# A change to a kernel

A Trainium2 kernel in raw Bass. Each change is traced through the code before it is run; then its result is given, and at the end why.

## The inputs

From the reference program:

~~~python
D_MODEL = 1024
BATCH = 1
SEQ = 256
DEPTH = 2
HEAD_DIM = 64
ROPE_THETA = 10000.0
EPS = 1e-6
Q_BLOCK = 128
A_HEADS = 4
MOBA_BLOCK = 256
MOBA_TOPK = 3
B_HEADS = 8
B_KV_HEADS = 2
WINDOW = 128
C_HEADS = 4
C_HALF = HEAD_DIM // 2
N_BRANCH = 3
D_FF = 2816
CONV_W = 3
A_W = A_HEADS * HEAD_DIM
B_QW = B_HEADS * HEAD_DIM
B_KVW = B_KV_HEADS * HEAD_DIM
C_W = C_HEADS * HEAD_DIM
IN_SIZES = (A_W, A_W, A_W, B_QW, B_KVW, B_KVW, C_W, C_W, C_W, N_BRANCH * D_MODEL)
IN_COLS = sum(IN_SIZES)
SPLIT_POINTS = tuple(np.cumsum(IN_SIZES)[:-1].tolist())
RWKV_HEADS = 8
RWKV_HEAD_DIM = 64
RWKV_WIDTH = RWKV_HEADS * RWKV_HEAD_DIM
DECAY_LORA = 64
AAA_LORA = 64
GATE_LORA = 128
RWKV_GN_EPS = 64e-5
RWKV_COLS = 3 * RWKV_WIDTH + DECAY_LORA + AAA_LORA + GATE_LORA
CONF_WIDTH = 256
CONF_CONV_WIDTH = 31
CONF_COLS = 2 * CONF_WIDTH
SHORT_WIDTH = 256
SHORT_CONV_WIDTH = 3
SHORT_COLS = 3 * SHORT_WIDTH
N_BRANCHES = 3
GATE_COLS = N_BRANCHES * D_MODEL
N_EXPERTS = 8
TOP_K = 2
def setup_inputs(seed=0):
    out = dict(first_inputs(seed))
    for name, value in second_inputs(seed + 1).items():
        if name != "x":
            out[name + "_2"] = value
    return out
def setup_inputs(seed=0):
    import zlib
    import numpy as np
    out = dict(_drawn_inputs(seed))
    spreads = {}
    factors = {'qn_a': 7.883,
     'kn_a': 8.0,
     'qn_b': 8.0,
     'kn_b': 8.0,
     'sinks': 7.046,
     'qn_c': 3.396,
     'kn_c': 3.256,
     'subln': 3.274,
     'conv_b': 4.725,
     'rwkv_w2_2': 8.0,
     'rwkv_a0_2': 5.546,
     'rwkv_k_k_2': 43.535,
     'rwkv_k_a_2': 7.489,
     'rwkv_ln_g_2': 30.483,
     'rwkv_ln_b_2': 29.517,
     'conf_dw_b_2': 5.206,
     'conf_ln_g_2': 21.696,
     'conf_ln_b_2': 23.408}
    for name, (base, spread) in spreads.items():
        noise = np.random.default_rng([zlib.crc32(name.encode()), seed]).standard_normal(out[name].shape)
        drawn = base * np.exp(spread * noise) if base else spread * noise
        out[name] = __import__('jax').numpy.asarray(drawn.astype(out[name].dtype))
    for name, factor in factors.items():
        out[name] = (out[name] * factor).astype(out[name].dtype)
    return out
~~~

## The kernel

This version passes the check below. Parts that the changes do not touch are left out, as marked.

~~~python
from contextlib import ExitStack
import numpy as np
import concourse.bass as bass
from concourse import mybir
F32 = mybir.dt.float32
F32R = mybir.dt.float32r
ALU = mybir.AluOpType
ACT = mybir.ActivationFunctionType
AX = mybir.AxisListType
P = 128
SEQ = 256
TB = SEQ // P
D = 1024
KT = D // P
DEPTH = 2
FF = 2816
FJ = FF // 256
# ... lines 18 to 20 left out
HD = 64
# ... lines 22 to 30 left out
N_IN1 = 21
N_PROJ = 4
N_OUT = 4
# ... lines 34 to 38 left out
FFN_0 = MIX2_0 + MIX2
# ... lines 40 to 47 left out
def ffn_order():
    order = []
    for j in range(FJ):
        order += [("gate", j), ("up", j)]
        if j:
            order.append(("down", j - 1))
    return order + [("down", FJ - 1)]
def moe_order():
    order = []
# ... lines 57 to 63 left out
FFN_UNIT = {key: n for n, key in enumerate(ffn_order())}
class Rotation:
    def __init__(self, early, late, turnover):
        self.at = [i % early if i < turnover else (i - turnover) % late for i in range(FFN)]
# ... lines 68 to 90 left out
        self.at, self.size = {}, 0
    def add(self, name, width):
        self.at[name] = (self.size, width)
# ... lines 94 to 117 left out
        self.now, self.steps, self.kind, self.start = 0, {}, "once", 0
    def done(self, *key):
        key = self._named(key)
        self.now += 1
        self.steps[key] = (self.kind, self.now - self.start)
        return self.sem, 1
    def _value(self, kind, n, lag=0):
# ... lines 125 to 132 left out
    def of(self, *key):
        last = self._named(key)
        key = last if last in self.steps or last in self.known else key
        return self.sem, self._value(*(self.steps.get(key) or self.known.get(key, ("once", 1))))
# ... lines 137 to 143 left out
        self.kind, self.start = "turn", self.now
# ... lines 145 to 149 left out
        self.kind, self.start = "after", self.now
        self.where["turn"], self.where["last"] = self.where["turns"], True
def emit(nc, known, stream, par_d, cst_d, rows_d, x_d, out_d, n_stages):
# ... lines 153 to 155 left out
    with ctx:
# ... lines 157 to 168 left out
        xT = sb("xT", KT * SEQ)
        xT_at = nc.sbuf_base - 4 * KT * SEQ
        gates = sb("gates", 24 * SEQ)
        gates_at = nc.sbuf_base - 4 * 24 * SEQ
        yT = sb("yT", KT * SEQ)
        yT_at = nc.sbuf_base - 4 * KT * SEQ
        small = sb("small", 512)
        mh = sb("minus_half", 1)
        Z = sb("Z", 21504)
        z_at = nc.sbuf_base - 4 * 21504
        def rounded(name, at, width, base=None):
            return nc.alloc_sbuf_tensor_at(name, [P, width], F32R, offset=(z_at if base is None else base) + 4 * at)[:, :]
# ... lines 181 to 186 stand in the diff
        in_hi = rounded("in_hi", 17408, 2 * UNIT)
        ring_lo = rounded("ring_lo", 0, RING * UNIT, ring_at)
        x1_hi, x1_lo = (rounded(n, a, KT * SEQ, base).rearrange("p (k n) -> p k n", k=KT)
                        for n, a, base in (("x1_hi", 0, xT_at), ("x1_lo", 10368, None)))
        mix_hi = rounded("mix_hi", 6144, SPLIT * UNIT)
        first_hi = rounded("first_hi", 0, UNIT)
        gates_lo = rounded("gates_lo", 0, 24 * SEQ, gates_at).rearrange("p (k n) -> p k n", k=24)
        sum_hi = x1_hi
        aside_lo = rounded("aside_lo", 13312, 2 * UNIT)
        out_hi = [rounded(f"out_hi{n}", at, UNIT, base) for n, (at, base) in
                  enumerate(((19456, None), (17408, None), (4096, None), (0, yT_at)))]
# ... lines 198 to 201 left out
        banks = [ctx.enter_context(nc.psum_tensor(f"bank{i}", [P, 512], F32))[:, :] for i in range(8)]
# ... lines 203 to 217 left out
        T = steps("matmul_done")
        A = steps("scalar_done")
        V = steps("vector_done")
# ... lines 221 to 252 left out
            return s_moe_slot[b], e * (16 * MOE_SLOT.uses[b]) + 16 * MOE_SLOT.nth(i)
        def moe_part(w, i):
            b = MOE_PART.at[i]
            if b < SPLIT:
                return w[:, b * UNIT:(b + 1) * UNIT]
# ... lines 258 to 265 stand in the diff
        QK_PAIRS = [(0, 2), (2, 2), (4, 2), (6, 2), (8, 1), (9, 2), (11, 2)]
        JOBS = []
        for h in range(4):
            JOBS.append(("a", h, h // 2, 64 * (h % 2), h // 2, 2 + h // 2, 64 * (h % 2), 64, h * 64))
        for h in range(8):
# ... lines 271 to 279 left out
        PAIR_OF = {c + j: i for i, (c, m) in enumerate(QK_PAIRS) for j in range(m)}
# ... lines 281 to 292 left out
        def norm_cols(i):
            c, m = QK_PAIRS[i]
            return slice(norm_at(c), norm_at(c) + m * TB * tile_heads(c))
        def attention_schedule():
            out, step_at = [], [2 * k for k in STEP_IN]
            def step(half):
# ... lines 299 to 441 left out
        def _(sp):
# ... lines 443 to 459 left out
            for u in range(n_main):
                if HOME[u] in HOME[:u]:
                    user = max(w for w in range(u) if HOME[w] == HOME[u])
                    split = any(f <= user < f + FFN for f in ffn_starts)
                    sp.wait_ge(*(V.of("lo", user) if split else T.of("unit", user)))
# ... lines 465 to 523 left out
        def _(pe):
            where["last"] = False
            mm = nc.tensor.matmul
# ... lines 527 to 537 left out
            def first_unit(src, tag, l, ready, cleared, u, w, x, ahead, weights=None):
                def product(tb, ks):
                    return tokens_split(banks[3], w, x, (tb,), ready=lambda k: V.of("x_lo", tag, l, tb, k), ks=ks,
# ... lines 541 to 547 left out
                turn_block(src, tag, l, 1, ready[1], lambda k: V.of("x_lo", tag, l, 0, k | 1))
                if not ahead and not weights:
                    pe.wait_ge(*V.of("lo", u))
                product(0, range(ahead, KT))
                product(1, range(KT)).then_inc(*T.done("unit", u))
# ... lines 553 to 559 left out
            def features(bank, w, c, ks):
                wv = w.rearrange("p (k n) -> p k n", k=KT)
                for k in ks:
                    r = mm(bank[:, c * SEQ:(c + 1) * SEQ], wv[:, k, c * P:(c + 1) * P], xk[:, k, :],
                           start=(k == 0), stop=(k == KT - 1))
                return r
            def features_split(bank, w, x, halves=(0, 1)):
                for c in halves:
                    for k in range(KT):
                        at = slice(k * 256 + c * P, k * 256 + (c + 1) * P)
                        for a, b in ((0, 0), (0, 1), (1, 0)):
# ... lines 571 to 576 stand in the diff
                    for k in ks:
                        if weights:
                            pe.wait_ge(*weights(k))
                        if ready:
                            pe.wait_ge(*ready(k))
                        for a, b in ((0, 0), (0, 1), (1, 0)):
                            r = mm(bank[:, tb * SEQ:(tb + 1) * SEQ], x[b][:, k, tb * P:(tb + 1) * P],
                                   w[a][:, k * 256:(k + 1) * 256], start=(k == 0 and a == b), stop=(k == KT - 1 and a == 1))
                return r
            def ffn_parts(n):
                return (part(w_hi, n), part(w_lo, n)), (x_hi, x_lo)
            def rows_split(j, n, key):
                last = j == FJ - 1
                order = [(c, tb, half) for c in range(2) for tb in range(TB) for half in range(2)]
                if last:
                    order = [(c, tb, half) for tb in range(TB) for half in range(2) for c in range(2)]
                for c, tb, half in order:
                    for a, b in ((h_hi, w_hi), (h_lo, w_hi), (h_hi, w_lo)):
                        r = mm(banks[2 * tb + half], a[:, j % 2, c, tb * P:(tb + 1) * P],
# ... lines 596 to 601 left out
            def project(l, blk, splits, u0, last_ready, bank_free=None, last_turned=None):
# ... lines 603 to 606 left out
                for n, (c, b) in enumerate(BRANCHES[blk]):
                    bank = banks[4 + n % 4]
# ... lines 609 to 629 left out
            def project_out(l, blk, u0):
# ... lines 631 to 633 left out
                for n, c, tb, half in steps:
# ... lines 635 to 643 left out
                    if (c, tb, half) == (1, 1, 1):
                        r.then_inc(*T.done("unit", u))
# ... lines 646 to 648 left out
            def block1(l):
# ... lines 650 to 655 left out
                def half(n, c):
# ... lines 657 to 665 left out
                    if c:
                        r.then_inc(*T.done("unit", u))
                    if (n, c) == (1, 1):
                        turn_first("b1", l)
                for kind, n in SCHED:
# ... lines 671 to 700 left out
                    elif kind == "score":
# ... lines 702 to 710 left out
                        for late in range(2):
                            for bank, (br, h, ot, ob, qt, kt, base, kk_, vc) in zip(score_banks(n), PAIRS[n]):
                                q = qk[base:base + kk_, qt * SEQ:(qt + 1) * SEQ]
                                k = qk[base:base + kk_, kt * SEQ:(kt + 1) * SEQ]
                                if late:
                                    mm(bank[:, 128:384], q[:, 128:256], k, start=True, stop=True).then_inc(*T.done("score", l, n))
# ... lines 717 to 728 left out
                    elif kind == "value" and values_in(n):
# ... lines 730 to 732 left out
                        for late in range(2):
                            for j in range(2):
                                br, h, ot, ob, qt, kt, base, kk_, vc = PAIRS[n][j] if br_pairs(n) else PAIRS[n - 1 + j][1]
                                dst, turned = banks[3][ob:ob + HD, 0:SEQ], probTs[turned_to(n)][:, j * 384:(j + 1) * 384]
                                if late:
                                    mm(dst[:, 128:256], vtm[:, 1, vc:vc + HD], turned[:, 256:384], start=False, stop=True)\
                                        .then_inc(*T.done("value", l, n))
                                else:
                                    mm(dst, vtm[:, 0, vc:vc + HD], turned[:, 0:256], start=True, stop=False)
                for i in range(2):
# ... lines 743 to 745 left out
                    r = mm(banks[0][:, i * SEQ:(i + 1) * SEQ], ct("ones64"), cs[:, i * SEQ:(i + 1) * SEQ],
                           start=True, stop=True)
                r.then_inc(*T.done("csum", l))
                pe.wait_ge(*A.of("in1", l, N_IN1 - 1))
                pe.wait_ge(*A.of("y", l, 5))
                project(l, "b1", (2, 4, 2), u0 + N_IN1, lambda: pe.wait_ge(*V.of("cnormed", l)))
                project_out(l, "b1", u0 + N_IN1 + N_PROJ)
                f0 = u0 + N_IN1 + N_PROJ + N_OUT
                first_unit(wides["f1"], "f1", l, [V.of("normed", "f1", l, tb) for tb in range(TB)], V.of("x_out", "b1", l, 1),
                           f0, *ffn_parts(0), 6)
                for (kind, j), n in FFN_UNIT.items():
                    u = f0 + n
                    if n == 0:
                        continue
                    pe.wait_ge(*V.of("lo", u))
                    if kind == "down":
# ... lines 762 to 770 stand in the diff
                        turn_first("f1", l)
                        T.same(("gate", l, 0), ("first", "f1", l))
                T.same(("rows", "f1", l, 1, 1), ("unit", u))
            def swiglu():
                first_unit(xr, "f2", 0, [V.of("x1", 0, tb) for tb in range(TB)], V.of("lnres", "ln1", 0, 1), FFN_0, *ffn_parts(0), KT)
                for (kind, j), n in FFN_UNIT.items():
                    u = FFN_0 + n
                    if n == 0:
                        continue
                    pe.wait_ge(*V.of("lo", u))
                    if kind == "down":
# ... lines 782 to 790 stand in the diff
                        turn_first("f2", 0)
                        T.same(("dense_gate", 0), ("first", "f2", 0))
                T.same(("rows", "f2", 0, 1, 1), ("unit", u))
            def rwkv(l, fill, conformer):
                tc = nc.tensor
                def heads_and_chunks(hs):
                    return [(h, slice(64 * c, 64 * c + 64)) for h in hs for c in range(2)]
                fill(START_FILL[0])
                pe.wait_ge(*A.of("tanh", l))
                for x in range(2):
                    for t in range(4):
                        r = mm(banks[2 * x + t // 2][:, (t % 2) * SEQ:(t % 2 + 1) * SEQ],
# ... lines 803 to 808 left out
                for i in range(2):
                    mm(banks[i], ct("ones64"), flat(t3)[:, i * 512:(i + 1) * 512], start=True, stop=True)\
# ... lines 811 to 836 left out
                for p in range(TB):
# ... lines 838 to 894 left out
                    for cc in range(2):
# ... lines 896 to 904 left out
                        for t in range(4):
                            dst = banks[0][ch, t * P:(t + 1) * P]
# ... lines 907 to 920 left out
                        for t in range(4):
                            dst, two = banks[3][:, t * P:(t + 1) * P], slice(t * P, (t + 1) * P)
# ... lines 923 to 925 left out
                        for t in range(4):
                            dst = banks[2][ch, t * P:(t + 1) * P]
# ... lines 928 to 939 left out
            def mixer(l, u0):
# ... lines 941 to 946 left out
                def quarter(n, q):
# ... lines 948 to 952 left out
                    if q == 3:
                        r.then_inc(*T.done("unit", u))
                for n in range(1, 7):
# ... lines 956 to 961 left out
                    features_split(banks[4 + n % 4], (part(mix_hi, n), slot_lo(u0 + n)), (x_hi, x_lo))\
                        .then_inc(*T.done("unit", u0 + n))
# ... lines 964 to 966 left out
                def conformer(step):
                    bank = banks[4 + fill.next_unit() % 4]
# ... lines 969 to 977 left out
                    r.then_inc(*T.done(("confmean", "confvar")[step], l))
# ... lines 979 to 1008 left out
            if n_stages == 4:
# ... lines 1010 to 1015 left out
                mm(three[:, 2, :], ct("ones"), sel[:, 1, 0:8], start=False, stop=True).then_inc(*T.done("places"))
# ... lines 1017 to 1028 left out
                def turn(n, peeled, last=False):
                    where["turn"] = n
                    def up(kind, j):
# ... lines 1032 to 1051 left out
                    def down(j):
# ... lines 1053 to 1057 left out
                        order = [(c, half) for c in range(2) for half in range(2)]
                        if last and j == FJ - 1:
                            order = [(c, half) for half in range(2) for c in range(2)]
# ... lines 1061 to 1118 left out
        def _(sc):
            where["last"] = False
            act_ = nc.scalar.activation
            def xT_out(tag, l, gain):
                for k in (0, 1, 4, 5):
                    sc.wait_ge(*T.of("turned", tag, l, 1, k | 1))
                    src = turn_bank(k)[:, (k % 2) * SEQ:(k % 2 + 1) * SEQ]
                    act_(xk[:, k, :], src, ACT.Copy, scale=pr(gain, k) if gain else 1.0)\
                        .then_inc(*A.done("xT", tag, l))
            def x_block_out(tb, k):
                sc.wait_ge(*T.of("turned", "f2", 1, tb, k | 1))
                at = slice(tb * P, (tb + 1) * P)
                src = turn_bank(k).rearrange("p (c n) -> p c n", c=2)[:, :, at]
                act_(xk[:, k:k + 2, at], src, ACT.Copy).then_inc(*A.done("x_block", tb, k))
            def x_hi_out(tag, l, tb, gain, dst=x_hi, ks=range(KT)):
                for k in ks:
                    at = slice(tb * P, (tb + 1) * P)
# ... lines 1136 to 1138 left out
                    if gain:
                        act_(dst[:, k, at], src[:, k % 2, :], ACT.Copy, scale=pr(gain, k)).then_inc(*A.done("x_hi", tag, l, tb, k))
                    elif k % 2:
                        act_(dst[:, k - 1:k + 1, at], src, ACT.Copy).then_inc(*A.done("x_hi", tag, l, tb, k))
            def tokens_out(tag, l, u):
                sc.wait_ge(*T.of("unit", u))
                act_(first_tokens, banks[3], ACT.Copy).then_inc(*A.done("first_tokens", tag, l))
            def out_split(o0, n, free):
# ... lines 1147 to 1149 left out
                act_(out_hi[n], slot(o0 + n), ACT.Copy).then_inc(*A.done("hi", o0 + n))
            def sum_split(blk, l, n):
                sc.wait_ge(*V.of("merged", blk, l, 8 + n))
                at = 8 * BRANCHES[blk][0][1] + 2 * n
                act_(sum_hi[:, 2 * n:2 * n + 2, :], gk[:, at:at + 2, :], ACT.Copy).then_inc(*A.done("sum_hi", blk, l, n))
            def ffn_split(f0, n):
                sc.wait_ge(*loaded(f0 + n))
                if n >= SPLIT:
# ... lines 1158 to 1172 stand in the diff
                act_(junk[:, at], xr[:, tb, at], ACT.Square, accum_out=sm(f"ss{tag}", 4)[:, 2 * tb + half:2 * tb + half + 1])\
                    .then_inc(*A.done("ss", tag, l, tb, half))
                if half:
                    sc.wait_ge(*A.last())
            def block1(l):
                u0 = l * LAYER1
                def split(n):
                    if n < N_IN1:
                        sc.wait_ge(*loaded(u0 + n))
                        if n >= 3:
                            sc.wait_ge(*T.of("unit", u0 + n - 2))
                        act_(in_half(n) if n else first_hi, slot(u0 + n), ACT.Copy).then_inc(*A.done("hi", u0 + n))
                if l:
                    sc.wait_ge(*T.of("unit", u0 - SPLIT))
                    split(0)
                    sc.wait_ge(*T.of("unit", u0 - 2))
# ... lines 1189 to 1193 left out
                    x_hi_out("b1", l, 0, f"attn_norm{l}", x1_hi, range(2, KT))
                    x_hi_out("b1", l, 1, f"attn_norm{l}", x1_hi)
                else:
# ... lines 1197 to 1202 left out
                    for q in range(4):
                        at = slice(q * 512, (q + 1) * 512)
                        act_(first_hi[:, at], slot(u0)[:, at], ACT.Copy).then_inc(*A.done("hi", u0, q))
                    x_hi_out("b1", l, 1, f"attn_norm{l}", x1_hi)
                    split(1)
                def unit(n):
                    u = u0 + n
                    bank = banks[4 + n % 2] if n else banks[2]
                    sc.wait_ge(*(T.of("unit", u) if n else T.of("first", "b1", l)))
# ... lines 1212 to 1217 left out
                    elif n == 5:
                        act_(qk[:, 8 * SEQ:9 * SEQ], bank[:, 0:SEQ], ACT.Copy, scale=pr(f"q_gain{l}", 8)).then_inc(*A.done("q8", l))
                        act_(squares[:, 8 * SEQ:9 * SEQ], bank[:, 0:SEQ], ACT.Square).then_inc(*A.done("square", l, 8))
                        act_(vb_rows, bank[:, SEQ:2 * SEQ], ACT.Copy).then_inc(*A.done("in1", l, n))
                    elif n < 9:
                        c = QK_TILES[2 * n]
                        act_(squares[:, c * SEQ:(c + 2) * SEQ], bank, ACT.Square).then_inc(*A.done("square", l, c + 1))
# ... lines 1225 to 1230 left out
                for kind, n in SCHED:
# ... lines 1232 to 1271 left out
                    elif kind == "turn":
# ... lines 1273 to 1276 left out
                        if br_pairs(n):
                            act_(to[:, 0:512], banks[2], ACT.Copy).then_inc(*A.done("probT", l, n))
                            for j in range(2):
                                act_(to[:, (4 + j) * P:(5 + j) * P], turned_late(n, j), ACT.Copy)\
                                    .then_inc(*A.done("probT", l, n))
                        else:
                            act_(to[:, (n % 2) * 384:(n % 2 + 1) * 384], banks[2][:, 0:384], ACT.Copy).then_inc(*A.done("probT", l, n))
                    elif kind == "value" and values_in(n):
                        ot = PAIRS[n][0][2]
                        sc.wait_ge(*T.of("value", l, n))
                        act_(yk[:, ot, :], banks[3][:, 0:SEQ], ACT.Copy).then_inc(*A.done("y", l, ot))
                unit(N_IN1 - 1)
                sc.wait_ge(*T.of("csum", l))
                act_(rs[:, 0, :], banks[0], ACT.Sqrt, bias=sm("rms_eps", 1), scale=1.0 / HD).then_inc(*A.done("crms", l))
                o0 = u0 + N_IN1 + N_PROJ
# ... lines 1292 to 1298 left out
                ffn_split(u0 + N_IN1 + N_PROJ + N_OUT, 0)
                for half in range(2):
                    rms_sum("f1", l, 0, half, V.of("x_out", "b1", l, 0, half))
                ffn_split(u0 + N_IN1 + N_PROJ + N_OUT, 1)
                rms_sum("f1", l, 1, 0, V.of("x_out", "b1", l, 1, 0))
                x_hi_out("f1", l, 0, f"mlp_norm{l}", ks=range(2))
                rms_sum("f1", l, 1, 1, V.of("x_out", "b1", l, 1, 1))
                x_hi_out("f1", l, 0, f"mlp_norm{l}", ks=range(2, KT))
                x_hi_out("f1", l, 1, f"mlp_norm{l}")
                def evacuate(kind, j):
# ... lines 1309 to 1315 stand in the diff
                    if j == 0:
# ... lines 1317 to 1323 stand in the diff
                        sc.wait_ge(*V.of("conv", "gate", l, j))
                        act_(act[:, j % 2, :], flat(cg[:, j % 2, :, :]), ACT.Silu).then_inc(*A.done("silu1", l, j))
                with_splits("f1", l, u0 + N_IN1 + N_PROJ + N_OUT, evacuate)
# ... lines 1327 to 1336 stand in the diff
                sc.wait_ge(*A.last())
                act_(lnjunk, xr[:, tb, :], ACT.Square, bias=sm("negmean", 2)[:, tb:tb + 1],
                     accum_out=sm("lnsq", 2)[:, tb:tb + 1]).then_inc(*A.done("lnsq", tag, l, tb))
            def layer_norm_and_hi(tag, l, to, to_l):
# ... lines 1341 to 1346 left out
                x_hi_out(to, to_l, 0, None, ks=range(4, KT))
                x_hi_out(to, to_l, 1, None)
            def mixer(l, u0):
# ... lines 1350 to 1352 left out
                def split(n):
                    sc.wait_ge(*loaded(u0 + n))
                    if n >= SPLIT:
                        sc.wait_ge(*T.of("unit", u0 + n - SPLIT))
                    act_(part(mix_hi, n), slot(u0 + n), ACT.Copy).then_inc(*A.done("hi", u0 + n))
                for n in range(2):
                    sc.wait_ge(*T.of("unit", u0 - SPLIT + n))
# ... lines 1360 to 1365 left out
                sc.wait_ge(*V.of("x_lo", "b2", l, 1, KT - 1))
                xT_out("b2", l, None)
                def unit(n):
                    u = u0 + n
                    bank = banks[4 + n % 4] if n else banks[2]
                    bv = bank.rearrange("p (b n) -> p b n", b=2)
                    sc.wait_ge(*(T.of("unit", u) if n else T.of("first", "b2", l)))
                    if n == 0 and l:
                        sc.wait_ge(*T.of("unit", FFN_0 + FFN - 1))
                    if n == 0 and l == 0:
                        sc.wait_ge(*V.of("conv", "up", DEPTH - 1, FJ - 1))
# ... lines 1377 to 1382 left out
                    elif n < 12:
                        dst = conf[:, 0:2, :] if n == 7 else short[:, 2 * (n - 9):2 * (n - 9) + 2, :]
                        act_(dst, bv, ACT.Copy).then_inc(*A.done("in2", l, n))
# ... lines 1386 to 1417 left out
                for n, x in enumerate((2, 2, 0, 0, 1, 1)):
                    sc.wait_ge(*T.of("tm", l, n))
                    act_(tm[:, x, n % 2, :], banks[2 + n % 2], ACT.Copy).then_inc(*A.done("tm", l, n))
                fill(START_FILL[3])
                for p in range(TB):
                    fill(GRAM_FILL)
                    for lv in range(5):
                        for g in range(2):
# ... lines 1426 to 1428 left out
                            act_(lev[:, hs, :], got, ACT.Copy).then_inc(*A.done("lev", l, p, lv, g))
# ... lines 1430 to 1442 left out
                    for cc in range(2):
# ... lines 1444 to 1446 left out
                        act_(xs[ch, :], banks[0][ch, :], ACT.Copy).then_inc(*A.done("xs", l, c))
                        fill(sum(CHUNK_FILL[:2]))
                        sc.wait_ge(*T.of("o", l, c))
                        act_(rwo[ch, p, :], banks[2][ch, :], ACT.Copy).then_inc(*A.done("o", l, c))
# ... lines 1451 to 1482 left out
            if n_stages == 4:
                mixer(1, MIX2_1)
                for i in range(2):
                    sc.wait_ge(*moe_loaded(i, 0))
                    act_(moe_part(w_hi, i), moe_slot(i), ACT.Copy).then_inc(*A.done("first_hi", i))
# ... lines 1488 to 1491 left out
                for i in range(2):
                    sc.wait_ge(*T.of("gather0", i))
                    act_(flat(xe_hi[:, 4 * i:4 * i + 4, :]), banks[2 + i], ACT.Copy).then_inc(*A.done("xe0", i))
                def y_high(half, key):
                    act_(y_hi[:, half * 512:(half + 1) * 512], banks[half], ACT.Copy, scale=sm("slot_weight", 1)).then_inc(*key)
                def turn(n, peeled, last=False):
                    where["turn"] = n
                    order = moe_order()
                    def hT(j):
# ... lines 1501 to 1503 left out
                        elif not peeled:
                            sc.wait_ge(*T.before("moe_down", FJ - 1))
                        act_(hT_hi[:, j % 2, :], banks[6][:, 0:256], ACT.Copy).then_inc(*A.done("hT", j))
                    for half in range(2):
                        at = slice(half * 512, (half + 1) * 512)
                        if peeled:
                            act_(y_rows[:, half:half + 1], ct("ones", 0, 1), ACT.Copy).then_inc(*A.done("y", half))
                        else:
                            sc.wait_ge(*T.before("moe_down", FJ - 1))
                            act_(y_rows[:, at], banks[half], ACT.Copy).then_inc(*A.done("y", half))
                    for i in range(2, FFN + 2):
                        at = i % FFN
                        if i < FFN or not last:
# ... lines 1517 to 1522 left out
                            act_(moe_part(w_hi, at), moe_slot(at), ACT.Copy).then_inc(*A.done("moe_hi", at))
                        kind, j = order[i - 2]
                        if kind == "far":
# ... lines 1526 to 1528 left out
                            elif not peeled:
                                sc.wait_ge(*V.before("moe_hidden", FJ - 1))
                            act_(act_m[:, j % 2, :], banks[4 + j % 2][:, 0:256], ACT.Silu).then_inc(*A.done("moe_silu", j))
# ... lines 1532 to 1537 left out
                        if (kind, j) == ("down", FJ - 3):
                            for x in range(0 if last else 2):
                                sc.wait_ge(*T.of("gather", x))
                                act_(flat(xe_hi[:, 4 * x:4 * x + 4, :]), banks[2 + x], ACT.Copy).then_inc(*A.done("xe", x))
# ... lines 1542 to 1557 left out
        def _(ve):
# ... lines 1559 to 1570 left out
            def x_block_out(tb, k):
                ve.wait_ge(*T.of("turned", "f2", 1, tb, k | 1))
                at = slice(tb * P, (tb + 1) * P)
                src = turn_bank(k).rearrange("p (c n) -> p c n", c=2)[:, :, at]
                v.tensor_copy(xk[:, k:k + 2, at], src).then_inc(*V.done("x_block", tb, k))
            def x_lo_out(tag, l, tb, gain, hi=x_hi, lo=x_lo, ks=range(KT)):
                for k in ks:
                    at = slice(tb * P, (tb + 1) * P)
                    src = turn_bank(k).rearrange("p (c n) -> p c n", c=2)[:, :, at]
                    if k % 2 == 0:
                        ve.wait_ge(*A.of("x_hi", tag, l, tb, k | 1))
                    if gain:
                        v.scalar_tensor_tensor(out=lo[:, k, at], in0=src[:, k % 2, :], scalar=pr(gain, k),
                                               in1=hi[:, k, at].bitcast(F32), op0=ALU.mult, op1=ALU.subtract)\
                            .then_inc(*V.done("x_lo", tag, l, tb, k))
                    elif k % 2 == 0:
                        v.tensor_tensor(lo[:, k:k + 2, at], src, hi[:, k:k + 2, at].bitcast(F32), ALU.subtract)\
                            .then_inc(*V.done("x_lo", tag, l, tb, k))
                    else:
                        V.same(("x_lo", tag, l, tb, k), ("x_lo", tag, l, tb, k - 1))
# ... lines 1591 to 1598 left out
                                ALU.subtract).then_inc(*V.done("sum_lo", blk, l, n))
            def ffn_split(f0, n):
                ve.wait_ge(*A.of("hi", f0 + n))
                if n >= SPLIT:
# ... lines 1603 to 1614 stand in the diff
                    ve.wait_ge(*T.of(*key[1]))
                v.tensor_copy(flat(h_hi[:, j % 2, :, :]), h).then_inc(*V.done("h_hi"))
                own()
                v.tensor_tensor(flat(h_lo[:, j % 2, :, :]), h, flat(h_hi[:, j % 2, :, :]).bitcast(F32), ALU.subtract)\
# ... lines 1619 to 1663 left out
            def merge(blk, l, ns=range(12)):
                first = BRANCHES[blk][0][1]
                for n in ns:
# ... lines 1667 to 1669 left out
                    if blk == "b1":
                        ve.wait_ge(*A.of("in1", l, N_IN1 - 1))
# ... lines 1672 to 1679 left out
            def block1(l):
# ... lines 1681 to 1829 left out
                o0 = u0 + N_IN1 + N_PROJ
# ... lines 1831 to 1840 left out
                f0 = u0 + N_IN1 + N_PROJ + N_OUT
                ffn_split(f0, 0)
                def second_split(i):
                    if i:
                        for q in ((0, 1) if i == 4 else (i + 1,) if i < 3 else ()):
                            at = slice(q * 512, (q + 1) * 512)
                            ve.wait_ge(*A.of("hi", f0 + 1))
                            v.tensor_tensor(part(w_lo, 1)[:, at], slot(f0 + 1)[:, at], part(w_hi, 1)[:, at].bitcast(F32),
                                            ALU.subtract).then_inc(*V.done("lo", f0 + 1))
                rms_norm("f1", l, ("b1", l), f"mlp_norm{l}", x_hi, x_lo, second_split)
                def evacuate(kind, j):
                    if kind == "down":
# ... lines 1853 to 1859 stand in the diff
                            d = dst[:, j % 2, c, lag:SEQ]
                            v.scalar_tensor_tensor(out=d, in0=bank[:, c * SEQ:(c + 1) * SEQ - lag],
                                                   scalar=pr(f"conv_w{l}", tap * 44 + c0 + 2 * j + c), in1=d,
                                                   op0=ALU.mult, op1=ALU.add).then_inc(*V.done("conv", kind, l, j))
                        own()
                    if kind == "up":
                        ve.wait_ge(*A.of("silu1", l, j))
# ... lines 1867 to 1882 stand in the diff
                def add_half(tb, half):
                    ve.wait_ge(*ready(tb, half))
                    add(tb, half, lnsum[:, 2 * tb + half:2 * tb + half + 1]).then_inc(*V.done("lnres", tag, l, tb))
                def add_and_sum(tb):
# ... lines 1887 to 1908 left out
                if by_half:
                    for tb in range(TB):
                        add_half(tb, 0)
                    for step in (add_and_sum, centre):
# ... lines 1913 to 1948 left out
            def mixer(l, u0):
# ... lines 1950 to 1973 left out
                def shift(n):
                    ve.wait_ge(*A.of("unshift", l, n))
                    bank = banks[4 + n % 4] if n else banks[2]
# ... lines 1977 to 2003 left out
                v.tensor_tensor(flat(a_), flat(kk), flat(t2), ALU.mult).then_inc(*V.done("at", l))
# ... lines 2005 to 2201 left out
            if n_stages == 4:
# ... lines 2203 to 2342 left out
                def turn(n, peeled, last=False):
                    where["turn"] = n
                    order = moe_order()
# ... lines 2346 to 2349 left out
                    for i in range(2, FFN + 2):
# ... lines 2351 to 2356 left out
                        if kind == "far":
# ... lines 2358 to 2360 left out
                            elif not peeled:
                                ve.wait_ge(*T.before("turned_hidden", FJ - 1))
# ... lines 2363 to 2592 left out
def lay_out(x):
    stream, par = np.empty((N_UNITS, P, UNIT), np.float32), {}
    at = [0]
# ... lines 2596 to 2598 left out
    def put_ffn(gate, up, down):
        gate, up, down = features_units(gate), features_units(up), rows_units(down)
        for kind, j in ffn_order():
            put({"gate": gate, "up": up, "down": down}[kind][j:j + 1])
    def put_expert(gate, up, down):
        pair, down = paired_units(gate, up), rows_units(down)
        for kind, j in moe_order():
            put(down[j:j + 1] if kind == "down" else pair[j, int(kind == "far")][None])
    for l in range(DEPTH):
# ... lines 2608 to 2619 left out
        two = lambda n: np.tile(x[n][l], 2).reshape(P, 1)
# ... lines 2621 to 2667 left out
~~~

## The check

Each version is built for the chip and then run in the instruction-level simulator with its race detector on. The run must end, and the outputs must be finite and agree with the reference within bounds. A version can fail by a data race, a semaphore race, a deadlock, NaN or inf, wrong values, a read of memory that it has not written, or a refusal by the build. The simulator fills memory that was never written with NaN and refuses most reads of bytes that still belong to an earlier tile.

## Change 1, to the kernel above

~~~diff
--- before.py
+++ after.py
@@ -181,6 +181,7 @@
         w_hi, w_lo = rounded("w_hi", 0, SPLIT * UNIT), rounded("w_lo", SPLIT * UNIT, SPLIT * UNIT)
         x_hi, x_lo = (rounded(n, a, KT * SEQ).rearrange("p (k n) -> p k n", k=KT)
                       for n, a in (("x_hi", 13440), ("x_lo", 15488)))
+        x_both = rounded("x_both", 13440, 2 * KT * SEQ).rearrange("p (x k n) -> p x k n", x=2, k=KT)
         h_hi, h_lo = (rounded(n, a, 1024).rearrange("p (b c n) -> p b c n", b=2, c=2)
                       for n, a in (("h_hi", 17536), ("h_lo", 18560)))
         w_hi_3, w_lo_3 = rounded("w_hi_3", 17408, UNIT), rounded("w_lo_3", 17408 + UNIT, UNIT)
@@ -258,8 +259,16 @@
             return w_hi_3 if w is w_hi else w_lo_3
         def turn_bank(k):
             return banks[(0, 1, 6, 7)[k // 2]]
-        def ffn_bank(kind, j):
-            return banks[2] if (kind, j) == ("gate", 0) else banks[4 + 2 * (j % 2) + (kind == "up")]
+        def wide(kind, j):
+            return kind != "down" and (kind, j) not in (("gate", 0), ("up", FJ - 1))
+        def wide_banks(kind):
+            return banks[4:6] if kind == "gate" else banks[6:8]
+        def low_part(kind):
+            return gates[:, 5120 + 512 * (kind == "up"):5120 + 512 * (kind == "up") + 512]
+        def summed(kind):
+            return gates[:, 4096 + 512 * (kind == "up"):4096 + 512 * (kind == "up") + 512]
+        def ffn_tile(kind, j):
+            return summed(kind) if wide(kind, j) else banks[2 if kind == "gate" else 6]
         def cols3(i):
             return slice(i * P, (i + 1) * P)
         QK_TILES = {0: 0, 1: 1, 2: 2, 3: 3, 6: 4, 7: 5, 8: 6, 9: 7, 10: 8, 12: 9, 13: 10, 14: 11, 15: 12}
@@ -571,6 +580,19 @@
                             r = mm(bank[:, c * SEQ:(c + 1) * SEQ], w[a][:, at], x[b][:, k, :],
                                    start=(k == 0 and a == b), stop=(k == KT - 1 and a == 1))
                 return r
+            def features_wide(two, w):
+                for c in range(2):
+                    for k in range(KT):
+                        at = slice(k * 256 + c * P, k * 256 + (c + 1) * P)
+                        mm(two[c], w[0][:, at], x_both[:, :, k, :], start=(k == 0), stop=False)
+                        r = mm(two[c][:, SEQ:2 * SEQ], w[1][:, at], x_hi[:, k, :], start=False, stop=(k == KT - 1))
+                return r
+            def ffn_in(kind, j, n, l):
+                if j - 1 > (kind == "gate") - 1:
+                    pe.wait_ge(*V.of("summed", kind, l, j - 1))
+                if wide(kind, j):
+                    return features_wide(wide_banks(kind), ffn_parts(n)[0])
+                return features_split(ffn_tile(kind, j), *ffn_parts(n))
             def tokens_split(bank, w, x, blocks=(0, 1), ready=None, ks=range(KT), weights=None):
                 r = None
                 for tb in blocks:
@@ -762,9 +784,7 @@
                         pe.wait_ge(*V.of("hidden1", l, j))
                         r = rows_split(j, n, ("f1", l))
                     else:
-                        if j >= 2:
-                            pe.wait_ge(*V.of("conv", kind, l, j - 2))
-                        r = features_split(banks[4 + 2 * (j % 2) + (kind == "up")], *ffn_parts(n))
+                        r = ffn_in(kind, j, n, l)
                     r.then_inc(*T.done("unit", u))
                     T.same((kind, l, j), ("unit", u))
                     if n == 1:
@@ -782,9 +802,7 @@
                         pe.wait_ge(*V.of("dense_hidden", j))
                         r = rows_split(j, n, ("f2", 0))
                     else:
-                        if j >= 2:
-                            pe.wait_ge(*V.of("dense_hidden", j - 2))
-                        r = features_split(banks[4 + 2 * (j % 2) + (kind == "up")], *ffn_parts(n))
+                        r = ffn_in(kind, j, n, "f2")
                     r.then_inc(*T.done("unit", u))
                     T.same(("dense_" + kind, j), ("unit", u))
                     if n == 1:
@@ -1158,15 +1176,24 @@
                     sc.wait_ge(*T.of("unit", f0 + n - SPLIT))
                 act_(part(w_hi, n), slot(f0 + n), ACT.Copy).then_inc(*A.done("hi", f0 + n))
             def with_splits(tag, l, f0, evacuate):
-                for n, step in enumerate(ffn_order()):
+                def low_out(kind, j):
+                    if not wide(kind, j):
+                        return
+                    sc.wait_ge(*T.of("unit", f0 + FFN_UNIT[(kind, j)]))
+                    if wide(kind, j - 1) and j:
+                        sc.wait_ge(*V.of("summed", kind, "f2" if tag == "f2" else l, j - 1))
+                    for c in range(2):
+                        act_(low_part(kind)[:, c * SEQ:(c + 1) * SEQ], wide_banks(kind)[c][:, SEQ:2 * SEQ], ACT.Copy)\
+                            .then_inc(*A.done("low", kind, "f2" if tag == "f2" else l, j))
+                order = ffn_order()
+                for n, step in enumerate(order):
                     if n + 2 < FFN:
                         ffn_split(f0, n + 2)
                     if n == 0:
                         tokens_out(tag, l, f0)
                         continue
-                    if n == 1:
-                        evacuate("gate", 0)
-                    evacuate(*step)
+                    low_out(*step)
+                    evacuate(*order[n - 1])
             def rms_sum(tag, l, tb, half, ready):
                 sc.wait_ge(*ready)
                 at = slice(half * 512, (half + 1) * 512)
@@ -1309,7 +1336,7 @@
                     if kind == "down":
                         return
                     dst, c0 = (cg, 0) if kind == "gate" else (cv, 22)
-                    sc.wait_ge(*T.of(kind, l, j))
+                    sc.wait_ge(*(V.of("summed", kind, l, j) if wide(kind, j) else T.of(kind, l, j)))
                     if j >= 2:
                         sc.wait_ge(*V.of("hidden1", l, j - 2))
                         sc.wait_ge(*A.of("silu1", l, j - 2))
@@ -1317,7 +1344,7 @@
                         sc.wait_ge(*T.of("unit", u0 + N_IN1 + N_PROJ + N_OUT - 1))
                     for c in range(2):
                         ch = c0 + 2 * j + c
-                        act_(dst[:, j % 2, c, :], ffn_bank(kind, j)[:, c * SEQ:(c + 1) * SEQ],
+                        act_(dst[:, j % 2, c, :], ffn_tile(kind, j)[:, c * SEQ:(c + 1) * SEQ],
                              ACT.Identity, scale=pr(f"conv_w{l}", 2 * 44 + ch), bias=pr(f"conv_b{l}", ch))\
                             .then_inc(*A.done("tap2", kind, l, j))
                     if kind == "up":
@@ -1327,10 +1354,10 @@
             def swiglu():
                 def evacuate(kind, j):
                     if kind == "gate":
-                        sc.wait_ge(*T.of("dense_gate", j))
+                        sc.wait_ge(*(V.of("summed", "gate", "f2", j) if wide(kind, j) else T.of("dense_gate", j)))
                         if j >= 2:
                             sc.wait_ge(*V.of("dense_hidden", j - 2))
-                        act_(act[:, j % 2, :], ffn_bank(kind, j), ACT.Silu).then_inc(*A.done("dense_silu", j))
+                        act_(act[:, j % 2, :], ffn_tile(kind, j), ACT.Silu).then_inc(*A.done("dense_silu", j))
                 with_splits("f2", 0, FFN_0, evacuate)
             def layer_norm_sum(tag, l, tb):
                 sc.wait_ge(*V.of("negmean", tag, l, tb))
@@ -1603,12 +1630,22 @@
                     ve.wait_ge(*T.of("unit", f0 + n - SPLIT))
                 v.tensor_tensor(part(w_lo, n), slot(f0 + n), part(w_hi, n).bitcast(F32), ALU.subtract)\
                     .then_inc(*V.done("lo", f0 + n))
-            def with_splits(f0, evacuate):
-                for n, step in enumerate(ffn_order()):
+            def with_splits(l, f0, evacuate):
+                def sum_wide(kind, j):
+                    if not wide(kind, j):
+                        return
+                    ve.wait_ge(*A.of("low", kind, l, j))
+                    for c in range(2):
+                        at = slice(c * SEQ, (c + 1) * SEQ)
+                        v.tensor_tensor(summed(kind)[:, at], wide_banks(kind)[c][:, 0:SEQ], low_part(kind)[:, at], ALU.add)\
+                            .then_inc(*V.done("summed", kind, l, j))
+                order = ffn_order()
+                for n, step in enumerate(order):
                     if n + 2 < FFN:
                         ffn_split(f0, n + 2)
-                    for s in ([("gate", 0), ("up", 0)] if n == 1 else [step] if n else []):
-                        evacuate(*s)
+                    if n:
+                        sum_wide(*step)
+                        evacuate(*order[n - 1])
             def hidden_parts(h, j, key):
                 own()
                 if j >= 2:
@@ -1853,7 +1890,7 @@
                         return
                     dst, c0 = (cg, 0) if kind == "gate" else (cv, 22)
                     ve.wait_ge(*A.of("tap2", kind, l, j))
-                    bank = ffn_bank(kind, j)
+                    bank = ffn_tile(kind, j)
                     for tap in (1, 0):
                         lag = 2 - tap
                         for c in range(2):
@@ -1867,16 +1904,16 @@
                         h = flat(hid[:, j % 2, :, :])
                         v.tensor_tensor(h, act[:, j % 2, :], flat(cv[:, j % 2, :, :]), ALU.mult).then_inc(*V.done("h"))
                         hidden_parts(h, j, (("hidden1", l, j), ("down", l, j - 2)))
-                with_splits(u0 + N_IN1 + N_PROJ + N_OUT, evacuate)
+                with_splits(l, u0 + N_IN1 + N_PROJ + N_OUT, evacuate)
             def swiglu():
                 def evacuate(kind, j):
                     if kind == "up":
                         ve.wait_ge(*A.of("dense_silu", j))
-                        ve.wait_ge(*T.of("dense_up", j))
+                        ve.wait_ge(*(V.of("summed", "up", "f2", j) if wide(kind, j) else T.of("dense_up", j)))
                         h = flat(hid[:, j % 2, :, :])
-                        v.tensor_tensor(h, act[:, j % 2, :], banks[4 + 2 * (j % 2) + 1], ALU.mult).then_inc(*V.done("h"))
+                        v.tensor_tensor(h, act[:, j % 2, :], ffn_tile(kind, j), ALU.mult).then_inc(*V.done("h"))
                         hidden_parts(h, j, (("dense_hidden", j), ("dense_down", j - 2)))
-                with_splits(FFN_0, evacuate)
+                with_splits("f2", FFN_0, evacuate)
             def layer_norm(tag, l, out_key, ready, add, lo=None, by_half=False):
                 lnsum, negmean, ms = sm("lnsum", 4), sm("negmean", 2), sm("ms", 2)
                 lnx = lnxs[0] if tag == "ln1" else lnxs[1 + l]
~~~

### Trace

1. The hunks in order.
- Hunk 1: new F32R name `x_both` at Z 13440, width 2·KT·SEQ = 4096, viewed as (x k n).
- Hunk 2: `ffn_bank` goes; `wide`, `wide_banks` (gate: banks 4,5; up: banks 6,7), `low_part`, `summed` (columns of `gates`) and `ffn_tile` come.
- Hunk 3: `features_wide` and `ffn_in` on the tensor queue.
- Hunks 4 and 5: the gate/up branch of both FFNs calls `ffn_in`; the waits on `conv` and `dense_hidden` of j-2 go.
- Hunk 6: scalar `with_splits` gains `low_out`, and evacuates one unit later.
- Hunks 7 to 9: scalar evacuations wait on `summed` where wide, and read `ffn_tile`.
- Hunk 10: vector `with_splits` gains `sum_wide` and the same lag.
- Hunks 11 to 13: vector evacuations read `ffn_tile`; callers pass the key `l` or "f2".

2. Does `x_both` cover the right bytes? `x_hi` spans 13440 to 15488 and `x_lo` 15488 to 17536; `x_both` spans 13440 to 17536. So x=0 is the high part and x=1 the low, with the same k and n order. The bytes are written under `x_hi` and `x_lo`, both F32R, and only read under `x_both`. No printed line reads one rounded name through another, so a builder check that goes by tensor name cannot be settled from the code; by address the bytes are written. `first_unit` runs `product(1, range(KT))` with `ready=lambda k: V.of("x_lo", tag, l, tb, k)`, so every k of both blocks is written before unit 1.

3. Is the arithmetic the same? For c and k, `mm(two[c], w[0][:, at], x_both[:, :, k, :], start=(k == 0), stop=False)` streams 2·256 = 512 columns into one 2 KiB bank, the limit the Trainium skill's PSUM page gives. Columns 0:256 get w_hi·x_hi and 256:512 get w_hi·x_lo. The second `mm` adds w_lo·x_hi to 256:512 with `start=False`. At k=0 the first product sets the bits over all 512 columns, so the second accumulates. Only one group is open per bank, since c selects the bank. Their sum is the three old products.

4. Columns 0:256 never see `stop=True`. Is that a fault? The PSUM page states that `last_mm` acts as 0x0. The value step of the kernel also leaves columns 0:128 of `dst` without a stop and the scalar engine reads them. The flag does not change the data.

5. Which units are wide? FJ = 11. The order is g0=0, u0=1, g1=2, u1=3, d0=4, then gate j at 3j-1, up j at 3j, down j-1 at 3j+1, ending g10=29, u10=30, d9=31, d10=32. `wide` excludes g0 (made by `first_unit`, turned into bank 2) and u10 (bank 6). `ffn_tile` gives banks 2 and 6 for just those.

6. Up 0 now writes banks 6 and 7, which `turn_bank` uses for k = 4..7. Can it overwrite an unread transpose? The x_lo waits of step 2 cover every k of block 1, and each x_lo waits on x_hi, so both printed readers have finished. Gate 1 takes banks 4 and 5, last used by the projections, whose consumers precede `x_out` and hence x_lo.

7. PE reuse waits: `if j - 1 > (kind == "gate") - 1`. For gate this is j ≥ 2, for up j ≥ 1, which are exactly the units whose predecessor of that kind was wide. Gate 2 waits `summed gate 1`; up 1 waits `summed up 0`; up 10 waits `summed up 9` before bank 6. `summed` is recorded under one key for c = 0 and c = 1, and `self.steps[key]` is overwritten, so the wait holds for the second. That follows `A.of("low", ...)`, also the second of two, so scalar reads are over as well. The removed waits guarded banks 4 to 7 against late evacuation; evacuation now reads `gates`.

8. Do scalar and vector touch one bank together? `low_out` reads columns 256:512 of both banks; `sum_wide` waits on its last increment, then reads 0:256. They are ordered. For u10 the tap2 read by scalar precedes the vector taps through `A.of("tap2", ...)`. Operands: each add takes one PSUM input and one SBUF input, which is legal.

9. `low_part` reuse: scalar waits `V.of("summed", kind, ..., j - 1)` when j > 0, so the vector read is done. For u10 `low_out` returns early.

10. `summed` reuse in f1. Vector trips: n=1 sums up 0 and evacuates gate 0; n=2 sums gate 1, evacuates up 0; n=3 sums up 1, evacuates gate 1; n=5 sums gate 2. Each evacuation waits on `tap2`, and `own()` follows each tap, so both scalar and vector reads precede the next sum of that kind. Middle trip: gate 5 is summed at 14, evacuated at 15, and gate 6 is summed at 17. Last: up 9 at 27, evacuated at 28; u10 has no sum.

11. `summed` reuse in f2. The gate reader is scalar Silu. Vector waits `dense_silu` j in up j's evacuation at 3j+1, before gate j+1's sum at 3j+2. The up reader is vector itself, followed by `own()` in `hidden_parts`. Its same-engine read after write has `V.of("summed", "up", "f2", j)`; in f1 the tap2 wait carries it, since scalar waited `summed`.

12. Are the `gates` columns free? The highest is 5632+512 = 6144 = 24·SEQ, in bounds. `gates` and `gates_lo` feed the branch merge and `project_out`, which end before `x_out` and so before unit 1. Scalar's first write waits on unit 1, and vector's on that. Any use of 4096:6144 by names in left-out lines during the FFN is not visible. Later gate writes follow the residual of that FFN.

13. Can the lag deadlock? With SPLIT = 3 (`mix_hi` at 6144 = 3·2048), trip n first splits unit n+2, waiting on unit n-1. Unit n needs lo n from trip n-2 and an earlier sum. Scalar trip n: low of n needs unit n; evacuation of n-1 needs the sum from vector trip n-1. Vector trip n: the sum needs scalar's low of trip n, issued before that trip's evacuation. Up j on scalar at trip 3j+1 waits `conv gate j`, done by vector at 3j. Down j (3j+4) waits `hidden`, made at 3j+1. The end: u10 is evacuated at 31, and d10 at 32 has what it needs. No cycle appears.

14. Keys agree: f1 uses l on all three engines; f2 uses "f2" through `"f2" if tag == "f2" else l`. Left-out uses of `ffn_bank` cannot be checked.

15. No fault was found. The riskiest new access is the reuse of banks 6 and 7 by every up unit, closed by `pe.wait_ge(*V.of("summed", kind, l, j - 1))` and, for up 0, by the x_lo waits. Residual doubt sits on the `x_both` alias and hidden users of `gates`. The forecast is a pass.

Verdict before the run: it passes the check (chance of passing: 79 in 100).

### Result

The version read memory that it had not written, or went out of bounds.

~~~text
RuntimeError: Attempt to read data for sbuf tensor x_both_53 (id: 22) accessed memory that's potentially conflicting with
  - x_hi_51 (line 180, 
~~~

## Trying a fix

The simulator refuses a read through `x_both_53` (id 22) because its bytes conflict with `x_hi_51`; line 180, printed beside `x_hi_51`, is the allocation in `rounded`. The message is cut, so no reader line or further name is seen. `x_hi_out` and `x_lo_out` write under `x_hi` and `x_lo`. The first wide product, up 0, reads columns 13440 to 17536 through a third allocation that nothing writes. Step 2 noticed the alias but accepted it by address. The added `x_both = rounded(...)` set this off. A repair must give writers and reader one tensor. Slicing both halves from one allocation keeps addresses, shapes and the 512-column product; writing under two names would not. `summed` and `low_part` already write and read through `gates`.

~~~diff
--- before.py
+++ after.py
@@ -180,7 +180,8 @@
             return nc.alloc_sbuf_tensor_at(name, [P, width], F32R, offset=(z_at if base is None else base) + 4 * at)[:, :]
         w_hi, w_lo = rounded("w_hi", 0, SPLIT * UNIT), rounded("w_lo", SPLIT * UNIT, SPLIT * UNIT)
-        x_hi, x_lo = (rounded(n, a, KT * SEQ).rearrange("p (k n) -> p k n", k=KT)
-                      for n, a in (("x_hi", 13440), ("x_lo", 15488)))
-        x_both = rounded("x_both", 13440, 2 * KT * SEQ).rearrange("p (x k n) -> p x k n", x=2, k=KT)
+        x_parts = rounded("x_both", 13440, 2 * KT * SEQ)
+        x_hi, x_lo = (x_parts[:, a:a + KT * SEQ].rearrange("p (k n) -> p k n", k=KT)
+                       for a in (0, KT * SEQ))
+        x_both = x_parts.rearrange("p (x k n) -> p x k n", x=2, k=KT)
         h_hi, h_lo = (rounded(n, a, 1024).rearrange("p (b c n) -> p b c n", b=2, c=2)
                       for n, a in (("h_hi", 17536), ("h_lo", 18560)))
~~~

`x_hi`, `x_lo` and `x_both` become views of one allocation, so the wide product reads bytes under the name that wrote them. The bounds stay 13440 to 17536 and no wait moves. New risk: other names share parts of this range, such as `aside_lo` and `w_hi_3`, and a check by whole tensor could now see a wider owner. The first refusal may also have hidden a left-out user of `gates` columns 4096 to 6144. A pass is more likely than not. Chance of passing: 75 in 100.

The patched version passed the check.

The run confirms the shared allocation; it passed in the simulator, and the patched version was not run on a chip. Addresses, instructions and waits are those of change 1, so the patch only quiets the ownership check while the program does the same as before. It gives up no overlap and no part of the change. The feared conflicts with `aside_lo`, `w_hi_3` and hidden users of `gates` did not show.

## Why change 1 failed

The deciding rule is in The check: the simulator "refuses most reads of bytes that still belong to an earlier tile", and each `rounded` call allocates a tensor of its own. Before the change, `x_hi` and `x_lo` were written and read under their own names. The Trainium skill's SBUF page says an operand is a start address with steps and counts, so a chip would read the written bytes; only the checker objects (not run on a chip).

The trace in hindsight. Step 2 reached the place and let it go. It called the name check something that "cannot be settled from the code" and went on with "by address the bytes are written". The assumption was that address coverage is enough. The check as stated and the `nc.alloc_sbuf_tensor_at` call in `rounded` already spoke against it. Step 15 kept the alias only as residual doubt.

A slip in step 1: the diff has twelve hunks, so "Hunks 11 to 13" should be hunks 11 and 12. Step 9 says that scalar waits on `summed` of j - 1 "when j > 0"; gate 1 has no such wait, because `wide("gate", 0)` is false, and it needs none, because gate 0 never uses `low_part`. The patched version keeps the orders of steps 7 to 11, and its run showed no race in them.

To carry over. When a change adds a second fixed-address allocation over live SBUF bytes, check that each read goes through the allocation that was written; a wider view should be the one allocation, with the narrower names sliced from it.
